# A change to a kernel

A Trainium2 kernel in Tile. Each change is traced through the code before it is run; then its result is given, and at the end why.

## The inputs

From the reference program:

~~~python
D_MODEL = 1024
BATCH = 1
SEQ = 2048
DEPTH = 1
HEAD_DIM = 64
N_MIXERS = 4
GROUP_WIDTH = D_MODEL // N_MIXERS
N_GROUP_HEADS = GROUP_WIDTH // HEAD_DIM
MIX_WIDTH = N_MIXERS * GROUP_WIDTH
N_IN_SLICES = 13
IN_WIDTH = N_IN_SLICES * GROUP_WIDTH
DILATED_PAIRS = ((128, 1), (512, 4), (2048, 16))
ATT_BLOCK = 128
SGU_CHUNK = 128
POOL_SIZES = (2, 4, 8, 16)
POOL_CH = GROUP_WIDTH // len(POOL_SIZES)
RET_CHUNK = 128
NORM_EPS = 1e-6
kernel_name = "hymba_hybrid_dilated_sgu_pool_retention"
_drawn_inputs = setup_inputs
def setup_inputs(seed: int = 0) -> dict:
    key = jax.random.key(seed)
    ks = jax.random.split(key, 12)
    f32 = jnp.float32
    nrm = lambda k, shape: jax.random.normal(k, shape, f32)
    return {
        "x": nrm(ks[0], (BATCH, SEQ, D_MODEL)),
        "pre_g": 1.0 + 0.05 * nrm(ks[1], (DEPTH, D_MODEL)),
        "w_in": nrm(ks[2], (DEPTH, D_MODEL, IN_WIDTH)) * D_MODEL ** -0.5,
        "sgu_g": 1.0 + 0.05 * nrm(ks[3], (DEPTH, GROUP_WIDTH)),
        "sgu_w": nrm(ks[4], (DEPTH, N_GROUP_HEADS, SGU_CHUNK, SGU_CHUNK)) * SGU_CHUNK ** -0.5,
        "sgu_b": 1.0 + 0.05 * nrm(ks[5], (DEPTH, N_GROUP_HEADS, SGU_CHUNK)),
        "pool_w": nrm(ks[6], (DEPTH, len(POOL_SIZES), POOL_CH, POOL_CH)) * POOL_CH ** -0.5,
        "pool_scale": 1.0 + 0.1 * nrm(ks[7], (DEPTH, GROUP_WIDTH)),
        "ret_g": 1.0 + 0.05 * nrm(ks[8], (DEPTH, GROUP_WIDTH)),
        "w_out": nrm(ks[9], (DEPTH, MIX_WIDTH, D_MODEL)) * MIX_WIDTH ** -0.5,
        "post_g": 1.0 + 0.05 * nrm(ks[10], (DEPTH, D_MODEL)),
    }
def setup_inputs(seed=0):
    import zlib
    import numpy as np
    out = dict(_drawn_inputs(seed))
    spreads = {}
    factors = {}
    for name, (base, spread) in spreads.items():
        noise = np.random.default_rng([zlib.crc32(name.encode()), seed]).standard_normal(out[name].shape)
        drawn = base * np.exp(spread * noise) if base else spread * noise
        out[name] = __import__('jax').numpy.asarray(drawn.astype(out[name].dtype))
    for name, factor in factors.items():
        out[name] = (out[name] * factor).astype(out[name].dtype)
    return out
~~~

## The kernel

This version passes the check below.

~~~python
from contextlib import ExitStack
import numpy as np
import concourse.bass as bass
import concourse.tile as tile
from concourse import mybir
from concourse._compat import with_exitstack
F32 = mybir.dt.float32
F32R = mybir.dt.float32r
I32 = mybir.dt.int32
AF = mybir.ActivationFunctionType
ALU = mybir.AluOpType
PSUM = bass.MemoryType.PSUM
DRAM = bass.MemoryType.DRAM
P = 128
SEQ = 2048
DM = 1024
KT = DM // P
GRP = 512
NG = SEQ // GRP
HALF = 1024
HD = 64
EPS = 1e-6
RSQRT_SEED = 0x5F3759DF
POOL_SIZES = (2, 4, 8, 16)
DILS = (1, 4, 16)
COL = {n: i * 256 for i, n in enumerate(
    ("aq", "ak", "av", "ag", "bu", "bv", "bg", "cx", "cg", "dq", "dk", "dv", "dg"))}
C_ID, C_DEC, C_ZETA, C_XI, C_CD, C_INVP, C_CNT, C_MIX = 0, 128, 640, 896, 1152, 1408, 1410, 1442
T_1, T_4, T_16, T_HEAD = 0, 256, 512, 640
MASKED = 1e30
def mix_constants():
    f = np.float32
    c = np.zeros((P, C_MIX), f)
    c[:, C_ID:C_ID + P] = np.eye(P, dtype=f)
    log_g = np.log(f(1.0) - np.exp2(f(-5.0) - np.arange(4, dtype=f))).astype(f)
    i = np.arange(P, dtype=f)
    diff = i[:, None] - i[None, :]
    scale = f(HD ** -0.5)
    for h in range(4):
        p, s = h // 2, h % 2
        dec = np.where(diff >= 0, np.exp(log_g[h] * np.maximum(diff, f(0.0))), f(0.0)).astype(f)
        o = C_DEC + (s * 2 + p) * P
        c[:, o:o + P] = dec.T * scale
        c[:, C_ZETA + h * HD:C_ZETA + (h + 1) * HD] = (np.exp(log_g[h] * (P - 1 - i)).astype(f) * scale)[:, None]
        rows = slice(s * HD, (s + 1) * HD)
        c[rows, C_XI + p * P:C_XI + (p + 1) * P] = np.exp(log_g[h] * (i + 1)).astype(f)[None, :]
        c[rows, C_CD + p * P:C_CD + (p + 1) * P] = np.exp(log_g[h] * f(P)).astype(f)
        c[rows, C_INVP + p] = f(1.0) / f(POOL_SIZES[h])
        t = np.arange(16)
        c[rows, C_CNT + p * 16:C_CNT + (p + 1) * 16] = f(1.0) / np.minimum(t + 1, POOL_SIZES[h]).astype(f)
    return c
def attention_tables():
    f = np.float32
    tab = np.zeros((P, 4, T_HEAD), f)
    pos = np.arange(P)
    p1 = 16 * (pos % 8) + pos // 8
    p4 = 4 * (pos % 32) + pos // 32
    k1 = np.concatenate([p1, P + p1])
    k4 = np.concatenate([np.concatenate([np.arange(32) * 4 + m, P + np.arange(32) * 4 + m]) for m in range(4)])
    slopes = np.exp2(f(-8.0) * (np.arange(4, dtype=f) + f(1.0)) / f(4.0)).astype(f)
    for h in range(4):
        for off, qi, ki, dil in ((T_1, p1, k1, 1), (T_4, p4, k4, 4), (T_16, pos, P + pos, 16)):
            dist = qi[:, None] + P - ki[None, :]
            band = (dist >= 0) & (dist <= P)
            tab[:, h, off:off + len(ki)] = np.where(band, -slopes[h] * f(HD ** 0.5) * (dist * dil).astype(f), f(-MASKED))
    return tab.reshape(P, 4 * T_HEAD)
@with_exitstack
def hymba(ctx: ExitStack, tc: tile.TileContext, x, pre_g, w_in, sgu_g, sgu_w, sgu_b, pool_w,
          pool_scale, ret_g, w_out, post_g, cmix, catt, out, dbg=None, npart=8):
    nc = tc.nc
    V, A, G, T, D = nc.vector, nc.scalar, nc.gpsimd, nc.tensor, nc.sync
    def r32(ap):
        return ap.bitcast(F32)
    def mm(o, lhsT, rhs, start, stop):
        T.matmul(o, lhsT, rhs, start=start, stop=stop, skip_group_check=True)
    def transpose(o, i, n=P):
        T.transpose(o, i, ident[:n, :n])
    cp = ctx.enter_context(tc.tile_pool(name="const", bufs=1))
    big = ctx.enter_context(tc.tile_pool(name="big", bufs=4))
    small = ctx.enter_context(tc.tile_pool(name="small", bufs=4))
    acc = ctx.enter_context(tc.tile_pool(name="acc", bufs=2, space=PSUM))
    dram = ctx.enter_context(tc.tile_pool(name="dram", bufs=1, space=DRAM))
    def scratch(name, shape):
        if dbg is not None and name in dbg:
            return dbg[name]
        return dram.tile(shape, F32, name=name)
    qk_d = [[scratch(f"qk{t}{e}", [2, P, SEQ]) for e in range(2)] for t in range(2)]
    v_d = scratch("vd", [4, SEQ, 2 * HD])
    ag_d = [scratch(f"agd{e}", [P, SEQ]) for e in range(2)]
    y_d = [[scratch(f"yd{g}_{e}", [P, 2, GRP]) for e in range(8)] for g in range(NG)]
    part_d = scratch("partd", [SEQ, DM])
    st_d = [scratch(f"std{p}", [2, 2, 3, SEQ]) for p in range(2)]
    f_d = [scratch(f"fd{p}", [2, 3, SEQ]) for p in range(2)]
    ident = cp.tile([P, P], F32, name="ident")
    def rsqrt(o, v, n):
        sh = small.tile([P, 16], I32, tag="rs_i", name="rs_i")[:, :n]
        V.tensor_scalar(sh, v.bitcast(I32), 1, None, ALU.arith_shift_right)
        yi = small.tile([P, 16], I32, tag="rs_y", name="rs_y")[:, :n]
        V.tensor_scalar(yi, sh, -1, RSQRT_SEED, ALU.mult, ALU.add)
        nh = small.tile([P, 16], F32, tag="rs_h", name="rs_h")[:, :n]
        V.tensor_scalar(nh, v, -0.5, None, ALU.mult)
        y = yi.bitcast(F32)
        for it in range(3):
            t = small.tile([P, 16], F32, tag="rs_t", name="rs_t")[:, :n]
            V.tensor_tensor(t, y, y, ALU.mult)
            V.tensor_tensor(t, t, nh, ALU.mult)
            y2 = o if it == 2 else small.tile([P, 16], F32, tag="rs_n", name="rs_n")[:, :n]
            V.scalar_tensor_tensor(y2, t, 1.5, y, ALU.add, ALU.mult)
            y = y2
    with ExitStack() as c1:
        k1 = c1.enter_context(tc.tile_pool(name="k1", bufs=1))
        p1 = c1.enter_context(tc.tile_pool(name="p1", bufs=1, reuse_waits="tile"))
        ps1 = c1.enter_context(tc.tile_pool(name="ps1", bufs=2, space=PSUM, reuse_waits="tile"))
        cm = k1.tile([P, C_MIX - P], F32, name="cm")
        pre_b = k1.tile([P, DM], F32, name="pre_b")
        D.dma_start(ident, cmix[:, :P])
        D.dma_start(pre_b, pre_g[0].partition_broadcast(P))
        dec = cm[:, C_DEC - P:C_ZETA - P].rearrange("j (s p i) -> j s p i", s=2, p=2)
        zeta = cm[:, C_ZETA - P:C_XI - P]
        xi = cm[:, C_XI - P:C_CD - P].rearrange("q (p i) -> q p i", p=2)
        cd = cm[:, C_CD - P:C_INVP - P].rearrange("q (p i) -> q p i", p=2)
        invp = cm[:, C_INVP - P:C_CNT - P]
        cnt = cm[:, C_CNT - P:C_MIX - P].rearrange("q (p t) -> q p t", p=2)
        wsT = k1.tile([P, 4, P], F32, name="wsT")
        b_bc = k1.tile([P, 2, P], F32, name="b_bc")
        ret_b = k1.tile([P, 256], F32, name="ret_b")
        pw = k1.tile([P, 2, P], F32, name="pw")
        cols = k1.tile([P, 2, 2], F32, name="cols")
        sg_col, sc_col = cols[:, 0], cols[:, 1]
        def load_tables():
            D.dma_start(cm, cmix[:, P:])
            D.dma_start(ret_b, ret_g[0].partition_broadcast(P))
            with nc.allow_non_contiguous_dma(reason="512 scalars"):
                D.dma_start(sg_col, sgu_g[0].rearrange("(e p) -> p e", p=P))
                D.dma_start(sc_col, pool_scale[0].rearrange("(e p) -> p e", p=P))
            G.memset(pw, 0.0)
            for h in range(4):
                p, s = h // 2, h % 2
                rows = slice(s * HD, (s + 1) * HD)
                D.dma_start(pw[rows, p, rows], pool_w[0, h])
                D.dma_start(b_bc[rows, p], sgu_b[0, h].partition_broadcast(HD))
            ws = p1.tile([P, 4, P], F32, tag="w2", bufs=W2, name="ws")
            D.dma_start(ws, sgu_w[0].rearrange("g t s -> t g s"))
            for h in range(4):
                pt = ps1.tile([P, 512], F32, tag="pt", bufs=2, name="ps_ws")
                transpose(pt[:, :P], ws[:, h])
                V.tensor_copy(wsT[:, h], pt[:, :P])
                G.affine_select(wsT[:, h], wsT[:, h], [[1, P]], ALU.is_ge, 0.0, base=0, channel_multiplier=-1)
        W2 = 6
        hT = {}
        def prologue(g, step):
            hh = big.tile([P, KT, GRP], F32R, tag="big", name=f"hh{g}")
            hl = big.tile([P, KT, GRP], F32R, tag="big", name=f"hl{g}")
            hT[g] = (hh, hl)
            for t0 in range(0, 4, step):
                xts, ss = [], small.tile([P, 16], F32, tag="ss", name="ss")[:, :step]
                for j in range(step):
                    xt = p1.tile([P, DM], F32, tag="xt", bufs=2, name="xt")
                    t = g * 4 + t0 + j
                    D.dma_start(xt, x[0, t * P:(t + 1) * P])
                    tt = slice((t0 + j) * P, (t0 + j + 1) * P)
                    A.activation(hl[:, :, tt], xt.rearrange("p (k d) -> p k d", k=KT), AF.Square,
                                 accum_out=ss[:, j:j + 1])
                    xts.append(xt)
                rstd = small.tile([P, 16], F32, tag="rstd", name="rstd")[:, :step]
                V.tensor_scalar(ss, ss, 1.0 / DM, EPS, ALU.mult, ALU.add)
                rsqrt(rstd, ss, step)
                for j in range(step):
                    xs = xts[j]
                    V.scalar_tensor_tensor(xs, xs, rstd[:, j:j + 1], pre_b, ALU.mult, ALU.mult)
                    tt = slice((t0 + j) * P, (t0 + j + 1) * P)
                    for kh in range(2):
                        pt = ps1.tile([P, 4, P], F32, tag="pt", bufs=2, name="ps_x")
                        for k in range(4):
                            transpose(pt[:, k], xs[:, (kh * 4 + k) * P:(kh * 4 + k + 1) * P])
                        ks = slice(kh * 4, kh * 4 + 4)
                        A.activation(hh[:, ks, tt], pt, AF.Copy)
                        V.tensor_tensor(hl[:, ks, tt], pt, r32(hh[:, ks, tt]), ALU.subtract)
        w_src = w_in[0].rearrange("(k p) e -> p k e", p=P)
        def weights(col, n):
            w = p1.tile([P, 2, KT, n], F32R, tag=f"w{n}", bufs=3 if n == P else 1, name=f"w{n}")
            kc = KT * P // n
            for k in range(0, KT, kc):
                raw = p1.tile([P, kc, n], F32, tag="raw", bufs=2, name="raw")
                D.dma_start(raw, w_src[:, k:k + kc, col:col + n])
                A.activation(w[:, 0, k:k + kc], raw, AF.Copy)
                V.tensor_tensor(w[:, 1, k:k + kc], raw, r32(w[:, 0, k:k + kc]), ALU.subtract)
            return w
        def proj_t(w, g):
            ps = acc.tile([P, GRP], F32, tag="acc", name="ps_t")
            hh, hl = hT[g]
            for k in range(KT):
                mm(ps, w[:, 0, k], hh[:, k], k == 0, False)
                mm(ps, w[:, 0, k], hl[:, k], False, False)
                mm(ps, w[:, 1, k], hh[:, k], False, k == KT - 1)
            return ps
        def proj_m(w, g, t2):
            ps = acc.tile([P, 2, 256], F32, tag="acc", name="ps_m")
            hh, hl = hT[g]
            for j in range(2):
                tt = slice((t2 * 2 + j) * P, (t2 * 2 + j + 1) * P)
                for k in range(KT):
                    mm(ps[:, j], hh[:, k, tt], w[:, 0, k], k == 0, False)
                    mm(ps[:, j], hh[:, k, tt], w[:, 1, k], False, False)
                    mm(ps[:, j], hl[:, k, tt], w[:, 0, k], False, k == KT - 1)
            return ps
        def w2(name, dt=F32):
            return p1.tile([P, GRP], dt, tag="w2", bufs=W2, name=name)
        def blocked(ap):
            return ap.rearrange("p (b i r) -> p b r i", b=4, r=16)
        def emit_y(y, e, g):
            ys = p1.tile([P, 2, GRP], F32R, tag="ys", bufs=2, name="ys")
            A.activation(ys[:, 0], y, AF.Copy)
            G.tensor_tensor(ys[:, 1], y, r32(ys[:, 0]), ALU.subtract)
            D.dma_start(y_d[g][e], r32(ys))
        def a_values(gs):
            w = weights(COL["av"], 256)
            for g in gs:
                for t2 in range(2):
                    ps = proj_m(w, g, t2).rearrange("p j (h d) -> p j h d", h=4)
                    vt = p1.tile([P, 2, 4, 2, HD], F32R, tag="ys", bufs=2, name="vt")
                    A.activation(vt[:, :, :, 0], ps, AF.Copy)
                    V.tensor_tensor(vt[:, :, :, 1], ps, r32(vt[:, :, :, 0]), ALU.subtract)
                    for j in range(2):
                        t = g * 4 + t2 * 2 + j
                        D.dma_start(v_d[:, t * P:(t + 1) * P].rearrange("h t d -> t h d"),
                                    r32(vt[:, j]).rearrange("p h l d -> p h (l d)"))
        def a_qk(which, e, gs):
            w = weights(COL["aq" if which == 0 else "ak"] + e * P, P)
            for g in gs:
                ps = blocked(proj_t(w, g))
                hi, lo = w2("qk_hi", F32R), w2("qk_lo", F32R)
                hi_b, lo_b = (z.rearrange("p (b r i) -> p b r i", b=4, r=16) for z in (hi, lo))
                A.activation(hi_b, ps, AF.Copy)
                V.tensor_tensor(lo_b, ps, r32(hi_b), ALU.subtract)
                D.dma_start(qk_d[which][e][0, :, g * GRP:(g + 1) * GRP], r32(hi))
                D.dma_start(qk_d[which][e][1, :, g * GRP:(g + 1) * GRP], r32(lo))
        def a_gate(e, gs):
            w = weights(COL["ag"] + e * P, P)
            for g in gs:
                sg = w2("ag_s")
                A.activation(sg.rearrange("p (b r i) -> p b r i", b=4, r=16), blocked(proj_t(w, g)), AF.Silu)
                D.dma_start(ag_d[e][:, g * GRP:(g + 1) * GRP], sg)
        def b_values(gs):
            w = weights(COL["bv"], 256)
            vn = p1.tile([P, 8, 256], F32, tag="hold", bufs=4, name="vn")
            mv = small.tile([P, 8, 2], F32, tag="lnmv", name="lnmv")
            for gi, g in enumerate(gs):
                for t2 in range(2):
                    ps = proj_m(w, g, t2)
                    c = gi * 4 + t2 * 2
                    A.activation(vn[:, c:c + 2], ps, AF.Copy)
                    for j in range(2):
                        st = small.tile([P, 6], F32, tag="lnst", name="lnst")
                        V.bn_stats(st, vn[:, c + j])
                        V.bn_aggr(mv[:, c + j], st)
            var = small.tile([P, 16], F32, tag="lnv", name="lnv")[:, :8]
            rstd = small.tile([P, 16], F32, tag="lnr", name="lnr")[:, :8]
            V.tensor_scalar(var, mv[:, :, 1], 1.0, EPS, ALU.mult, ALU.add)
            rsqrt(rstd, var, 8)
            for c in range(8):
                V.tensor_scalar(vn[:, c], vn[:, c], mv[:, c, 0:1], rstd[:, c:c + 1], ALU.subtract, ALU.mult)
            return vn
        def b_mix(vn, e, gs):
            wu = weights(COL["bu"] + e * P, P)
            t1s = []
            for gi, g in enumerate(gs):
                pm = ps1.tile([P, 4, P], F32, tag="br", bufs=4, name="ps_mix")
                for c in range(4):
                    for s in range(2):
                        h = 2 * e + s
                        mm(pm[s * HD:(s + 1) * HD, c], vn[:, gi * 4 + c, h * HD:(h + 1) * HD], wsT[:, h],
                           c == 0, c == 3)
                t1 = w2("b_t1")
                V.scalar_tensor_tensor(t1.rearrange("p (c t) -> p c t", c=4), pm, sg_col[:, e:e + 1],
                                       b_bc[:, e:e + 1].broadcast_to([P, 4, P]), ALU.mult, ALU.add)
                pu = proj_t(wu, g)
                V.tensor_tensor(t1, pu, t1, ALU.mult)
                t1s.append(t1)
            wg = weights(COL["bg"] + e * P, P)
            for g, t1 in zip(gs, t1s):
                sg = w2("b_sg")
                A.activation(sg, proj_t(wg, g), AF.Silu)
                G.tensor_tensor(t1, t1, sg, ALU.mult)
                emit_y(t1, 2 + e, g)
        halo = [None, None]
        def c_mix(e, gs):
            wx = weights(COL["cx"] + e * P, P)
            pcs = []
            for g in gs:
                xc = p1.tile([P, 16 + GRP], F32, tag="cx", bufs=1, name="c_x")
                if g == 0:
                    G.memset(xc[:, :16], 0.0)
                else:
                    G.tensor_copy(xc[:, :16], halo[e])
                A.activation(xc[:, 16:], proj_t(wx, g), AF.Copy)
                if g + 1 < NG:
                    halo[e] = small.tile([P, 16], F32, tag="halo", bufs=3, name="halo")
                    G.tensor_copy(halo[e], xc[:, GRP:])
                s_ = p1.tile([P, 16 + GRP], F32, tag="cs", bufs=2, name="c_s")
                G.tensor_tensor(s_[:, 1:], xc[:, 1:], xc[:, :-1], ALU.add)
                sums = s_
                lead, w_ = 1, 2
                top = 4 if e == 0 else 16
                while w_ < top:
                    n_ = p1.tile([P, 16 + GRP], F32, tag="cs", bufs=2, name="c_s")
                    lead += w_
                    last = 2 * w_ == top
                    rows = slice(HD, P) if last else slice(0, P)
                    G.tensor_tensor(n_[rows, lead:], sums[rows, lead:], sums[rows, lead - w_:-w_], ALU.add)
                    if last:
                        G.tensor_copy(n_[:HD, 16:], sums[:HD, 16:])
                    sums, w_ = n_, 2 * w_
                pl = w2("c_pl")
                V.scalar_tensor_tensor(pl, sums[:, 16:], invp[:, e:e + 1], xc[:, 16:], ALU.mult, ALU.subtract)
                if g == 0:
                    G.tensor_tensor(sums[:, 16:32], sums[:, 16:32], cnt[:, e], ALU.mult)
                    G.tensor_tensor(pl[:, :16], sums[:, 16:32], xc[:, 16:32], ALU.subtract)
                pc = ps1.tile([P, GRP], F32, tag="br", bufs=4, name="ps_c")
                mm(pc, pw[:, e], pl, True, True)
                pcs.append(pc)
            wg = weights(COL["cg"] + e * P, P)
            for g, pc in zip(gs, pcs):
                sg = w2("c_sg")
                A.activation(sg, proj_t(wg, g), AF.Silu)
                y = w2("c_y")
                V.scalar_tensor_tensor(y, pc, sc_col[:, e:e + 1], sg, ALU.mult, ALU.mult)
                emit_y(y, 4 + e, g)
        state = [None]
        def d_qk(which, gs, dst):
            for e in range(2):
                w = weights(COL["dq" if which == 0 else "dk"] + e * P, P)
                for gi, g in enumerate(gs):
                    ps = proj_t(w, g)
                    o = dst[:, e, gi * GRP:(gi + 1) * GRP]
                    if which == 0:
                        A.activation(o, ps, AF.Copy)
                    else:
                        V.tensor_copy(o, ps)
        def d_vg(which, gs, dst):
            w = weights(COL["dv" if which == 0 else "dg"], 256)
            for gi, g in enumerate(gs):
                for t2 in range(2):
                    ps = proj_m(w, g, t2)
                    o = dst[:, gi * 4 + t2 * 2:gi * 4 + t2 * 2 + 2]
                    A.activation(o, ps, AF.Copy if which == 0 else AF.Silu)
                    if which == 1:
                        G.tensor_tensor(o, o, ret_b.unsqueeze(1).broadcast_to([P, 2, 256]), ALU.mult)
        def d_chunks(gs, q, k, v, sg):
            for gi, g in enumerate(gs):
                of = p1.tile([P, 4, 4, HD], F32, tag="of", bufs=1, name="d_of")
                mv = small.tile([P, 16, 2], F32, tag="dmv", name="dmv")
                for c in range(4):
                    n = gi * 4 + c
                    tt = slice(n * P, (n + 1) * P)
                    if state[0] is None:
                        state[0] = p1.tile([P, 2, P], F32, tag="st", bufs=2, name="d_st")
                        G.memset(state[0], 0.0)
                    st = state[0]
                    qx = p1.tile([P, 2, P], F32, tag="qx", bufs=1, name="d_qx")
                    G.tensor_tensor(qx, q[:, :, tt], xi, ALU.mult)
                    it = w2("d_in").rearrange("j (s p i) -> j s p i", s=2, p=2)
                    for s in range(2):
                        pi = ps1.tile([P, 2, P], F32, tag="br", bufs=4, name="ps_in")
                        rows = slice(s * HD, (s + 1) * HD)
                        for p in range(2):
                            mm(pi[:, p], k[rows, p, tt], q[rows, p, tt], True, True)
                        V.tensor_tensor(it[:, s], pi, dec[:, s], ALU.mult)
                    pk = ps1.tile([P, 2, P], F32, tag="br", bufs=4, name="ps_k")
                    for p in range(2):
                        transpose(pk[:, p], k[:, p, tt])
                    kz = p1.tile([P, 256], F32, tag="kz", bufs=1, name="d_kz")
                    V.tensor_tensor(kz, pk.rearrange("j p d -> j (p d)"), zeta, ALU.mult)
                    po = ps1.tile([P, 256], F32, tag="br", bufs=4, name="ps_of")
                    for p in range(2):
                        mm(po[:, p * P:(p + 1) * P], qx[:, p], st[:, p], p == 0, False)
                    for h in range(4):
                        hs = slice(h * HD, (h + 1) * HD)
                        mm(po[:, hs], it[:, h % 2, h // 2], v[:, n, hs], False, h == 3)
                    A.activation(of[:, c], po.rearrange("i (h e) -> i h e", h=4), AF.Copy)
                    for h in range(4):
                        bs = small.tile([P, 6], F32, tag="dbs", name="dbs")
                        V.bn_stats(bs, of[:, c, h])
                        V.bn_aggr(mv[:, c * 4 + h], bs)
                    if g * 4 + c < 15:
                        pv = ps1.tile([P, 2, HD], F32, tag="br", bufs=4, name="ps_kv")
                        for h in range(4):
                            hs = slice(h * HD, (h + 1) * HD)
                            mm(pv[(h % 2) * HD:(h % 2 + 1) * HD, h // 2], kz[:, hs], v[:, n, hs], h < 2, h >= 2)
                        ns = p1.tile([P, 2, P], F32, tag="st", bufs=2, name="d_st")
                        G.tensor_tensor(ns, st, cd, ALU.mult)
                        for s in range(2):
                            rows = slice(s * HD, (s + 1) * HD)
                            V.tensor_tensor(ns[rows, :, rows], pv[rows], ns[rows, :, rows], ALU.add)
                        state[0] = ns
                var = small.tile([P, 16], F32, tag="dvar", name="dvar")
                rstd = small.tile([P, 16], F32, tag="drs", name="drs")
                V.tensor_scalar(var, mv[:, :, 1], 1.0, EPS, ALU.mult, ALU.add)
                rsqrt(rstd, var, 16)
                for c in range(4):
                    for h in range(4):
                        u = c * 4 + h
                        V.tensor_scalar(of[:, c, h], of[:, c, h], mv[:, u, 0:1], rstd[:, u:u + 1],
                                        ALU.subtract, ALU.mult)
                ofv = of.rearrange("i c h e -> i c (h e)")
                G.tensor_tensor(ofv, ofv, sg[:, gi * 4:gi * 4 + 4], ALU.mult)
                for e in range(2):
                    py = ps1.tile([P, GRP], F32, tag="br", bufs=4, name="ps_yd")
                    for c in range(4):
                        transpose(py[:, c * P:(c + 1) * P], ofv[:, c, e * P:(e + 1) * P])
                    ys = p1.tile([P, 2, GRP], F32R, tag="ys", bufs=2, name="ys")
                    A.activation(ys[:, 0], py, AF.Copy)
                    V.tensor_tensor(ys[:, 1], py, r32(ys[:, 0]), ALU.subtract)
                    D.dma_start(y_d[g][6 + e], r32(ys))
        for half in range(2):
            gs = (half * 2, half * 2 + 1)
            for g in gs:
                prologue(g, 1 if g == 0 else 2)
                if g == 0:
                    w_first = None
            a_values(gs)
            if half == 0:
                load_tables()
            dq = p1.tile([P, 2, HALF], F32, tag="hold", bufs=4, name="d_q")
            dk = p1.tile([P, 2, HALF], F32, tag="hold", bufs=4, name="d_k")
            d_qk(0, gs, dq)
            d_qk(1, gs, dk)
            dv = p1.tile([P, 8, 256], F32, tag="hold", bufs=4, name="d_v")
            d_vg(0, gs, dv)
            for e in range(2):
                a_qk(0, e, gs)
            dg = p1.tile([P, 8, 256], F32, tag="hold", bufs=4, name="d_g")
            d_vg(1, gs, dg)
            d_chunks(gs, dq, dk, dv, dg)
            for e in range(2):
                a_qk(1, e, gs)
            vn = b_values(gs)
            for e in range(2):
                a_gate(e, gs)
            for e in range(2):
                b_mix(vn, e, gs)
            for e in range(2):
                c_mix(e, gs)
    p2 = ctx.enter_context(tc.tile_pool(name="p2", bufs=1, reuse_waits="tile"))
    ps2 = ctx.enter_context(tc.tile_pool(name="ps2", bufs=2, space=PSUM, reuse_waits="tile"))
    post_b = p2.tile([P, DM], F32, name="post_b")
    D.dma_start(post_b, post_g[0].partition_broadcast(P))
    wo_src = w_out[0].rearrange("(e p) d -> p e d", p=P)
    wo = {}
    def out_weights(i):
        hi = big.tile([P, 4, DM], F32R, tag="big", name=f"wo_hi{i}")
        lo = big.tile([P, 4, DM], F32R, tag="big", name=f"wo_lo{i}")
        for e in range(4):
            raw = p2.tile([P, DM], F32, tag="z", bufs=3, name="wo_raw")
            D.dma_start(raw, wo_src[:, i * 4 + e])
            A.activation(hi[:, e], raw, AF.Copy)
            G.tensor_tensor(lo[:, e], raw, r32(hi[:, e]), ALU.subtract)
            wo[i * 4 + e] = (hi[:, e], lo[:, e])
    def attention(p):
        o = p2.tile([P, 3, SEQ], F32, tag="o", bufs=1, name="att_o")
        st = p2.tile([P, 2, 96], F32, tag="stat", bufs=2, name="att_st")
        k2b = p2.tile([P, SEQ], F32R, tag="m8", bufs=6, name="k2b")
        for s in range(2):
            rows = slice(s * HD, (s + 1) * HD)
            D.dma_start(r32(k2b[rows]), qk_d[1][p][1, rows])
        for s in range(2):
            h = 2 * p + s
            rows = slice(s * HD, (s + 1) * HD)
            other = slice((1 - s) * HD, (2 - s) * HD)
            q2 = p2.tile([P, SEQ], F32R, tag="m8", bufs=6, name="q2")
            k2a = p2.tile([P, SEQ], F32R, tag="m8", bufs=6, name="k2a")
            D.dma_start(r32(q2[rows]), qk_d[0][p][0, rows])
            D.dma_start(r32(q2[other]), qk_d[0][p][1, rows])
            for z in (rows, other):
                D.dma_start(r32(k2a[z]), qk_d[1][p][0, rows])
            tab = p2.tile([P, T_HEAD], F32, tag="tab", bufs=2, name="tab")
            D.dma_start(tab, catt[:, h * T_HEAD:(h + 1) * T_HEAD])
            for b, dil in enumerate(DILS):
                vt = p2.tile([P, 16, 2 * HD], F32R, tag="m8", bufs=6, name="att_v")
                if dil == 1:
                    for n4 in range(16):
                        pass
                    src = v_d[h].rearrange("(n i r) d -> r i n d", r=16, i=8)
                    for r in range(16):
                        D.dma_start(r32(vt[r * 8:(r + 1) * 8]), src[r])
                elif dil == 4:
                    src = v_d[h].rearrange("(j i m c) d -> j m i c d", j=4, m=4, c=4)
                    for j in range(4):
                        for m in range(4):
                            D.dma_start(r32(vt[m * 32:(m + 1) * 32, j * 4:j * 4 + 4]), src[j, m])
                else:
                    D.dma_start(r32(vt), v_d[h].rearrange("(i r) d -> i r d", r=16))
                qb = q2
                if dil != 1:
                    qb = p2.tile([P, SEQ], F32R, tag="m8", bufs=6, name="q2b")
                    if dil == 4:
                        src, dst = (z.rearrange(pat, j=4, w=4, m=4, c=4) for z, pat in (
                            (q2, "p (j w m c i) -> p c m j w i"), (qb, "p (j c m w i) -> p c m j w i")))
                        for c in range(4):
                            for m in range(4):
                                V.tensor_copy(dst[:, c, m], r32(src[:, c, m]))
                    else:
                        V.tensor_copy(qb.rearrange("p (r w i) -> p r w i", r=16, i=8),
                                      r32(q2).rearrange("p (w r i) -> p r w i", r=16, i=8))
                branch(p, s, b, dil, qb, k2a, k2b, vt, tab, o, st)
        combine(p, o, st)
    def branch(p, s, b, dil, q2, k2a, k2b, vt, tab, o, st):
        rows = slice(s * HD, (s + 1) * HD)
        other = slice((1 - s) * HD, (2 - s) * HD)
        if dil == 1:
            chains = [range(16)]
        elif dil == 4:
            chains = [[j * 4 + c for j in range(4)] for c in range(4)]
        else:
            chains = [[r] for r in range(16)]
        def qv(t, n):
            if dil == 1:
                return t[:, n * P:(n + 1) * P]
            if dil == 4:
                j, c = n // 4, n % 4
                return t.rearrange("p (w m c i) -> p c m w i", m=4, c=4, i=8)[:, c, :, j * 4:(j + 1) * 4]
            return t.rearrange("p (w r i) -> p r w i", r=16, i=8)[:, n]
        def kv(t, n, prev):
            if not prev:
                return qv(t, n)
            if dil == 1:
                return t[:, (n - 1) * P:(n + 1) * P]
            j, c = n // 4, n % 4
            return t.rearrange("p (w m c i) -> p c m w i", m=4, c=4, i=8)[:, c, :, (j - 1) * 4:(j + 1) * 4]
        t1 = tab[:, T_1:T_4]
        t4 = tab[:, T_4:T_16]
        t16 = tab[:, T_16:T_HEAD]
        def cur(t):
            return t[:, P:] if dil == 1 else t.rearrange("p (m w i) -> p m w i", m=4, w=2)[:, :, 1]
        def probs(n, prev):
            w = 256 if prev else P
            ps = ps2.tile([P, 256], F32, tag="s", bufs=2, name="ps_s")[:, :w]
            mm(ps, q2[:, n * P:(n + 1) * P], kv(k2a, n, prev), True, False)
            mm(ps, q2[rows, n * P:(n + 1) * P], kv(k2b[rows], n, prev), False, True)
            sc = p2.tile([P, 256], F32, tag="sc", bufs=3, name="att_s")[:, :w]
            pr = p2.tile([P, 256], F32, tag="pr", bufs=4, name="att_p")[:, :w]
            col = (b * 2 + s) * 16 + n
            if dil == 16:
                bias = t16
            elif prev:
                bias = t1 if dil == 1 else t4
            else:
                bias = cur(t1 if dil == 1 else t4)
            if dil == 4 and not prev:
                i0, o0 = (z.rearrange("p (m i) -> p m i", m=4) for z in (ps, sc))
            else:
                i0, o0 = ps, sc
            V.tensor_tensor_reduce(out=o0, in0=i0, in1=bias, scale=-(HD ** -0.5), scalar=3e38, op0=ALU.add, op1=ALU.min,
                                   accum_out=st[:, 0, col:col + 1])
            pi, po_ = sc, pr
            if dil == 4 and prev:
                pi = sc.rearrange("p (m w i) -> p w m i", m=4, w=2)
                po_ = pr.rearrange("p (w m i) -> p w m i", m=4, w=2)
            A.activation(po_, pi, AF.Exp, bias=st[:, 0, col:col + 1], scale=-1.0,
                         accum_out=st[:, 1, col:col + 1])
            return pr
        def finish(po, n4):
            tmp = p2.tile([P, GRP], F32, tag="ot", bufs=1, name="att_t")
            A.activation(tmp[rows], po[other], AF.Copy)
            if dil == 1:
                dst = o[rows, b, n4[0] * P:(n4[0] + 4) * P]
                V.tensor_tensor(dst, po[rows], tmp[rows], ALU.add)
                return
            if dil == 4:
                dst = o[rows, b].rearrange("p (j w m c i) -> p c j m w i", j=4, w=4, m=4, c=4)[:, n4[0] % 4]
                for j in range(4):
                    i0, i1 = (z[rows, j * P:(j + 1) * P].rearrange("p (m w i) -> p m w i", m=4, w=4)
                              for z in (po, tmp))
                    V.tensor_tensor(dst[:, j], i0, i1, ALU.add)
                return
            dst = o[rows, b].rearrange("p (w r i) -> p r w i", r=16, i=8)[:, n4[0]:n4[0] + 4]
            i0, i1 = (z[rows].rearrange("p (r w i) -> p r w i", r=4, i=8) for z in (po, tmp))
            V.tensor_tensor(dst, i0, i1, ALU.add)
        if dil == 16:
            for r0 in range(0, 16, 4):
                po = ps2.tile([P, GRP], F32, tag="o", bufs=2, name="ps_o")
                pt = ps2.tile([P, GRP], F32, tag="t", bufs=2, name="ps_pt")
                for j in range(4):
                    transpose(pt[:, j * P:(j + 1) * P], probs(r0 + j, False))
                hi = p2.tile([P, GRP], F32R, tag="pthi", bufs=2, name="pt_hi")
                lo = p2.tile([P, GRP], F32R, tag="ptlo", bufs=2, name="pt_lo")
                A.activation(hi, pt, AF.Copy)
                V.tensor_tensor(lo, pt, r32(hi), ALU.subtract)
                for j in range(4):
                    js = slice(j * P, (j + 1) * P)
                    mm(po[:, js], vt[:, r0 + j], hi[:, js], j == 0, False)
                    mm(po[:, js], vt[:, r0 + j], lo[:, js], False, j == 3)
                finish(po, list(range(r0, r0 + 4)))
            return
        for chain in chains:
            pr = {}
            po = {}
            def get(i):
                if i < len(chain) and i not in pr:
                    pr[i] = probs(chain[i], i > 0)
            def bank(i):
                if i // 4 not in po:
                    po[i // 4] = ps2.tile([P, GRP], F32, tag="o", bufs=2, name="ps_o")
                    return po[i // 4], True
                return po[i // 4], False
            for i0 in range(0, len(chain), 2):
                for i in (i0, i0 + 1, i0 + 2):
                    get(i)
                pt = ps2.tile([P, GRP], F32, tag="t", bufs=2, name="ps_pt")
                wd = 512 if i0 + 2 < len(chain) else 384
                for j in range(2):
                    own = pr[i0 + j]
                    transpose(pt[:, j * 256:j * 256 + P], own[:, P:] if i0 + j else own)
                    if i0 + j + 1 < len(chain):
                        transpose(pt[:, j * 256 + P:(j + 1) * 256], pr[i0 + j + 1][:, :P])
                hi = p2.tile([P, GRP], F32R, tag="pthi", bufs=2, name="pt_hi")[:, :wd]
                lo = p2.tile([P, GRP], F32R, tag="ptlo", bufs=2, name="pt_lo")[:, :wd]
                A.activation(hi, pt[:, :wd], AF.Copy)
                V.tensor_tensor(lo, pt[:, :wd], r32(hi), ALU.subtract)
                for j in range(2):
                    i = i0 + j
                    vb = vt[:, chain[i]]
                    more = i + 1 < len(chain)
                    if more and i % 4 != 3:
                        bk, first = bank(i)
                        cs = slice((i % 4) * P, (i % 4 + 2) * P)
                        mm(bk[:, cs], vb, hi[:, j * 256:(j + 1) * 256], first, False)
                        mm(bk[:, cs], vb, lo[:, j * 256:(j + 1) * 256], False, False)
                    else:
                        bk, first = bank(i)
                        cs = slice((i % 4) * P, (i % 4 + 1) * P)
                        mm(bk[:, cs], vb, hi[:, j * 256:j * 256 + P], first, False)
                        mm(bk[:, cs], vb, lo[:, j * 256:j * 256 + P], False, True)
                        if more:
                            bk, first = bank(i + 1)
                            mm(bk[:, :P], vb, hi[:, j * 256 + P:(j + 1) * 256], True, False)
                            mm(bk[:, :P], vb, lo[:, j * 256 + P:(j + 1) * 256], False, False)
                    if i % 4 == 3:
                        finish(po.pop(i // 4), chain[i - 3:i + 1])
    def combine(p, o, st):
        for stat in range(2):
            pt = ps2.tile([P, GRP], F32, tag="t", bufs=2, name="ps_st")
            transpose(pt[:96, :P], st[:, stat])
            sT = p2.tile([96, P], F32, tag="sT", bufs=2, name="sT")
            V.tensor_copy(sT[:32], pt[:32, :P])
            V.tensor_copy(sT[32:64].rearrange("q (w m i) -> q m w i", w=4, m=4),
                          pt[32:64, :P].rearrange("q (m w i) -> q m w i", w=4, m=4))
            V.tensor_copy(sT[64:], pt[64:96, :P])
            for s in range(2):
                for b, dil in enumerate(DILS):
                    r0 = (b * 2 + s) * 16
                    dst = st_d[p][stat, s, b]
                    if dil == 1:
                        D.dma_start(dst.rearrange("(n q) -> n q", n=16), sT[r0:r0 + 16])
                    elif dil == 4:
                        for j in range(4):
                            D.dma_start(dst.rearrange("(j k c i) -> j c k i", j=4, k=16, c=4)[j],
                                        sT[r0 + j * 4:r0 + j * 4 + 4].rearrange("c (k i) -> c k i", i=8))
                    else:
                        D.dma_start(dst.rearrange("(w r i) -> r w i", r=16, i=8),
                                    sT[r0:r0 + 16].rearrange("r (w i) -> r w i", i=8))
        for s in range(2):
            sv = p2.tile([P, 2, 3, 16], F32, tag="sv", bufs=2, name="sv")
            for stat in range(2):
                D.dma_start(sv[:, stat], st_d[p][stat, s].rearrange("b (q f) -> q b f", f=16))
            nm = small.tile([P, 16], F32, tag="nm", name="nm")
            V.tensor_tensor(nm, sv[:, 0, 0], sv[:, 0, 1], ALU.min)
            V.tensor_tensor(nm, nm, sv[:, 0, 2], ALU.min)
            df = small.tile([P, 3, 16], F32, tag="df", name="df")
            V.tensor_tensor(df, sv[:, 0], nm.unsqueeze(1).broadcast_to([P, 3, 16]), ALU.subtract)
            ew = small.tile([P, 3, 16], F32, tag="ew", name="ew")
            A.activation(ew, df, AF.Exp, scale=-1.0)
            V.tensor_tensor(df, ew, sv[:, 1], ALU.mult)
            V.tensor_tensor(nm, df[:, 0], df[:, 1], ALU.add)
            V.tensor_tensor(nm, nm, df[:, 2], ALU.add)
            V.reciprocal(nm, nm)
            V.tensor_tensor(ew, ew, nm.unsqueeze(1).broadcast_to([P, 3, 16]), ALU.mult)
            D.dma_start(f_d[p][s].rearrange("b (q f) -> q b f", f=16), ew)
        for g in range(NG):
            cs = slice(g * GRP, (g + 1) * GRP)
            fb = p2.tile([P, 3, GRP], F32, tag="fb", bufs=1, name="fb")
            for s in range(2):
                D.dma_start(fb[s * HD:(s + 1) * HD], f_d[p][s, :, cs].partition_broadcast(HD))
            sg = p2.tile([P, GRP], F32, tag="sga", bufs=1, name="sga")
            D.dma_start(sg, ag_d[p][:, cs])
            G.tensor_tensor(fb[:, 1], fb[:, 1], o[:, 1, cs], ALU.mult)
            G.tensor_tensor(fb[:, 2], fb[:, 2], o[:, 2, cs], ALU.mult)
            V.tensor_tensor(fb[:, 0], fb[:, 0], o[:, 0, cs], ALU.mult)
            V.tensor_tensor(fb[:, 0], fb[:, 0], fb[:, 1], ALU.add)
            V.tensor_tensor(fb[:, 0], fb[:, 0], fb[:, 2], ALU.add)
            y = p2.tile([P, GRP], F32, tag="ya", bufs=1, name="ya")
            V.tensor_tensor(y.rearrange("p (n i r) -> p n r i", n=4, r=16),
                            fb[:, 0].rearrange("p (n r i) -> p n r i", n=4, r=16),
                            sg.rearrange("p (n r i) -> p n r i", n=4, r=16), ALU.mult)
            ys = p2.tile([P, 2, GRP], F32R, tag="z", bufs=3, name="ysa")
            A.activation(ys[:, 0], y, AF.Copy)
            G.tensor_tensor(ys[:, 1], y, r32(ys[:, 0]), ALU.subtract)
            D.dma_start(y_d[g][p], r32(ys))
    def out_proj(t, es):
        g, tt = t // 4, slice((t % 4) * P, (t % 4 + 1) * P)
        yt = {}
        for es_, n in (((2, 3, 4, 5, 6, 7), 6), ((0, 1), 2)):
            if es_[0] in es:
                t_ = p2.tile([P, n, 2, P], F32R, tag=f"yt{n}", bufs=1, name=f"yt{n}")
                for i, e in enumerate(es_):
                    D.dma_start(r32(t_[:, i]), y_d[g][e][:, :, tt])
                    yt[e] = t_[:, i]
        res = []
        for n in range(2):
            ps = acc.tile([P, GRP], F32, tag="acc", name="ps_out")
            ns = slice(n * GRP, (n + 1) * GRP)
            for i, e in enumerate(es):
                hi, lo = wo[e]
                mm(ps, yt[e][:, 0], hi[:, ns], i == 0, False)
                mm(ps, yt[e][:, 0], lo[:, ns], False, False)
                mm(ps, yt[e][:, 1], hi[:, ns], False, i == len(es) - 1)
            res.append(ps)
        return res
    def partial(t):
        z = p2.tile([P, DM], F32, tag="z", bufs=3, name="z")
        for n, ps in enumerate(out_proj(t, (2, 3, 4, 5, 6, 7))):
            A.activation(z[:, n * GRP:(n + 1) * GRP], ps, AF.Copy)
        D.dma_start(part_d[t * P:(t + 1) * P], z)
    def final(t, have):
        z = p2.tile([P, DM], F32, tag="z", bufs=3, name="z")
        if have:
            D.dma_start(z, part_d[t * P:(t + 1) * P])
        for n, ps in enumerate(out_proj(t, (0, 1) if have else (2, 3, 4, 5, 6, 7, 0, 1))):
            ns = slice(n * GRP, (n + 1) * GRP)
            if have:
                V.tensor_tensor(z[:, ns], ps, z[:, ns], ALU.add)
            else:
                A.activation(z[:, ns], ps, AF.Copy)
        xr = p2.tile([P, DM], F32, tag="xr", bufs=1, name="xr")
        D.dma_start(xr, x[0, t * P:(t + 1) * P])
        ss = small.tile([P, 16], F32, tag="ss2", name="ss2")[:, :1]
        sq = p2.tile([P, DM], F32, tag="fb", bufs=1, name="sq")
        A.activation(sq, z, AF.Square, accum_out=ss)
        V.tensor_scalar(ss, ss, 1.0 / DM, EPS, ALU.mult, ALU.add)
        rstd = small.tile([P, 16], F32, tag="rstd2", name="rstd2")[:, :1]
        rsqrt(rstd, ss, 1)
        V.scalar_tensor_tensor(z, z, rstd, post_b, ALU.mult, ALU.mult)
        G.tensor_tensor(z, z, xr, ALU.add)
        D.dma_start(out[0, t * P:(t + 1) * P], z)
    out_weights(1)
    out_weights(0)
    for p in range(2):
        attention(p)
    for t in range(npart):
        partial(t)
    for t in range(SEQ // P):
        final(t, t < npart)
_INS = ["x", "pre_g", "w_in", "sgu_g", "sgu_w", "sgu_b", "pool_w", "pool_scale", "ret_g", "w_out", "post_g"]
_OUTS = [((1, SEQ, DM), "float32")]
def kernel(**inputs):
    import concourse.bacc as _bacc
    from concourse.bass_utils import run_bass_kernel_spmd as _run
    nc = _bacc.Bacc("TRN2", target_bir_lowering=False, num_devices=1)
    arrays, args = {}, []
    named = [(n, np.ascontiguousarray(inputs[n])) for n in _INS]
    named += [("cmix", mix_constants()), ("catt", attention_tables())]
    for name, a in named:
        arrays[f"in_{name}_dram"] = a
        args.append(nc.dram_tensor(f"in_{name}_dram", a.shape, mybir.dt.from_np(a.dtype), kind="ExternalInput").ap())
    for i, (shape, dtype) in enumerate(_OUTS):
        args.append(nc.dram_tensor(f"out_{i}_dram", shape, mybir.dt.from_np(np.dtype(dtype)),
                                   kind="ExternalOutput").ap())
    with tile.TileContext(nc) as tc:
        hymba(tc, *args)
    r = _run(nc, [arrays], core_ids=[0])
    return r.results[0]["out_0_dram"]
~~~

## The check

Each version is built for the chip and then run in the instruction-level simulator with its race detector on. The run must end, and the outputs must be finite and agree with the reference within bounds. A version can fail by a data race, a semaphore race, a deadlock, NaN or inf, wrong values, a read of memory that it has not written, or a refusal by the build. The simulator fills memory that was never written with NaN and refuses most reads of bytes that still belong to an earlier tile. Tile gives a tile its slot at its first write; tiles of one tag take their slots in the order in which the code first writes them, while other ready work may be reordered; a deadlock over slots is found when the kernel is built.

## Change 1, to the kernel above

~~~diff
--- before.py
+++ after.py
@@ -451,7 +451,7 @@
         hi = big.tile([P, 4, DM], F32R, tag="big", name=f"wo_hi{i}")
         lo = big.tile([P, 4, DM], F32R, tag="big", name=f"wo_lo{i}")
         for e in range(4):
-            raw = p2.tile([P, DM], F32, tag="z", bufs=3, name="wo_raw")
+            raw = p2.tile([P, DM], F32, tag="z", bufs=2, name="wo_raw")
             D.dma_start(raw, wo_src[:, i * 4 + e])
             A.activation(hi[:, e], raw, AF.Copy)
             G.tensor_tensor(lo[:, e], raw, r32(hi[:, e]), ALU.subtract)
@@ -537,7 +537,7 @@
             ps = ps2.tile([P, 256], F32, tag="s", bufs=2, name="ps_s")[:, :w]
             mm(ps, q2[:, n * P:(n + 1) * P], kv(k2a, n, prev), True, False)
             mm(ps, q2[rows, n * P:(n + 1) * P], kv(k2b[rows], n, prev), False, True)
-            sc = p2.tile([P, 256], F32, tag="sc", bufs=3, name="att_s")[:, :w]
+            sc = p2.tile([P, 256], F32, tag="sc", bufs=2, name="att_s")[:, :w]
             pr = p2.tile([P, 256], F32, tag="pr", bufs=4, name="att_p")[:, :w]
             col = (b * 2 + s) * 16 + n
             if dil == 16:
@@ -692,7 +692,7 @@
             V.tensor_tensor(y.rearrange("p (n i r) -> p n r i", n=4, r=16),
                             fb[:, 0].rearrange("p (n r i) -> p n r i", n=4, r=16),
                             sg.rearrange("p (n r i) -> p n r i", n=4, r=16), ALU.mult)
-            ys = p2.tile([P, 2, GRP], F32R, tag="z", bufs=3, name="ysa")
+            ys = p2.tile([P, 2, GRP], F32R, tag="ysa", bufs=1, name="ysa")
             A.activation(ys[:, 0], y, AF.Copy)
             G.tensor_tensor(ys[:, 1], y, r32(ys[:, 0]), ALU.subtract)
             D.dma_start(y_d[g][p], r32(ys))
@@ -717,12 +717,12 @@
             res.append(ps)
         return res
     def partial(t):
-        z = p2.tile([P, DM], F32, tag="z", bufs=3, name="z")
+        z = p2.tile([P, DM], F32, tag="z", bufs=2, name="z")
         for n, ps in enumerate(out_proj(t, (2, 3, 4, 5, 6, 7))):
             A.activation(z[:, n * GRP:(n + 1) * GRP], ps, AF.Copy)
         D.dma_start(part_d[t * P:(t + 1) * P], z)
     def final(t, have):
-        z = p2.tile([P, DM], F32, tag="z", bufs=3, name="z")
+        z = p2.tile([P, DM], F32, tag="z", bufs=2, name="z")
         if have:
             D.dma_start(z, part_d[t * P:(t + 1) * P])
         for n, ps in enumerate(out_proj(t, (0, 1) if have else (2, 3, 4, 5, 6, 7, 0, 1))):
@@ -734,7 +734,7 @@
         xr = p2.tile([P, DM], F32, tag="xr", bufs=1, name="xr")
         D.dma_start(xr, x[0, t * P:(t + 1) * P])
         ss = small.tile([P, 16], F32, tag="ss2", name="ss2")[:, :1]
-        sq = p2.tile([P, DM], F32, tag="fb", bufs=1, name="sq")
+        sq = p2.tile([P, DM], mybir.dt.bfloat16, tag="sq", bufs=1, name="sq")
         A.activation(sq, z, AF.Square, accum_out=ss)
         V.tensor_scalar(ss, ss, 1.0 / DM, EPS, ALU.mult, ALU.add)
         rstd = small.tile([P, 16], F32, tag="rstd2", name="rstd2")[:, :1]
~~~

### Trace

1. Hunks in order.
 - `out_weights`: `wo_raw`, tag "z", 3 slots to 2.
 - `probs`: `att_s`, tag "sc", 3 to 2.
 - `combine`: `ysa` leaves "z" for its own tag "ysa", one slot, same shape and dtype.
 - `partial` and `final`: `z`, 3 to 2, so all remaining users of "z" agree on 2.
 - `final`: `sq` leaves "fb" for a new tag "sq", bf16, one slot.
 - No PSUM bank or index changes.

2. Space in p2, bytes per partition, after the change.
 - post_b 4096, z 8192, o 24576, stat 1536, m8 49152: 87552.
 - tab 5120, sc 2048, pr 4096, ot 2048, pthi and ptlo 8192: 109056.
 - sT 1024, sv 768, fb 6144, sga 2048, ya 2048: 121088.
 - ysa 4096, yt6 6144, yt2 2048, xr 4096, sq 2048: 139520.
 - The net growth is -4096 - 1024 + 4096 + 2048 = +1024.

3. Outer pools: ident 512, big 4 x 16384 = 65536. In small, the four-slot tags sum to 1536 per slot, so 6144, plus halo 192: 6336. The total is 139520 + 72384 = 211904. The Trainium skill's SBUF page gives about 208 KiB usable, about 212,800, which leaves about 900.

4. Is that margin real? The first phase gives a cross-check.
 - k1: cm 5280 padded, pre_b 4096, wsT 2048, b_bc, ret_b and pw 3072, cols 32: 14528.
 - p1: w2 12288, xt 8192, w128 24576, w256 16384, raw 8192, ys 8192, hold 32768, cx 2112, cs 4224, st 2048, qx 1024, of 4096, kz 1024: 125120.
 - Together they are 139648, above the new p2's 139520. k1 and p1 close with `c1` before p2 opens, and that phase is built in the passing kernel. The new p2 therefore fits in the room already proven.

5. "z" with two slots in `out_weights`: trip e=0 takes slot 0, e=1 slot 1, and e=2 needs slot 0 back. Its readers are `A.activation(hi[:, e], raw, AF.Copy)` and the G subtract. Neither needs a later raw. The `hi` and `lo` tiles take all four "big" slots over i=1 and i=0, waiting only on phase 1 readers of hh and hl. Trip 8 behaves the same way.

6. "z" in `partial` and `final`: does z of t need z of t+1? In `partial`, two activations fill z and one DMA empties it. For t=0, 1, 2 the third waits only for the DMA of t=0. In `final`, the part_d load is the first write, and the slot is released by `D.dma_start(out[0, ...], z)`. Between these stand out_proj (yt2, acc with 2 slots and two results live), xr and sq, all taken in code order and drained by the same trip. At t=8 the first write moves to the activation after out_proj; its acc tiles both drain into the same z. No cycle arises.

7. "sc" with two slots: `get` calls probs for up to three chunks before a transpose. Would three sc be live? Each sc is written by tensor_tensor_reduce and last read by `A.activation(po_, pi, AF.Exp, ...)` inside the same probs call. The third waits for the first exp, which needs only a pr slot. Live pr tiles at i0=2 are indices 2, 3 and 4, and older ones are freed by earlier transposes; four slots suffice. For dil 16, one pr is consumed per call.

8. "ysa" with one slot: at g=0 A fills half 0, G fills half 1, and the DMA reads both. At g=1 A's write waits for that DMA. y, also one slot, is read by A and G and then freed. Through g=3 and into p=1 the chain is linear. Leaving "z" also removes its interleaving with wo_raw.

9. sq: `A.activation(sq, z, AF.Square, accum_out=ss)` writes bf16 to SBUF, and the Trainium skill's activation-table page lets bf16 or fp32 operands work and says the accumulator adds fp32 results. ss stays F32, so the sum of squares keeps its precision. sq has no reader. Even if squares were rounded before adding, 1024 independent relative errors near 2^-9 would move the mean by about 1e-4, and rstd by half that. A builder complaint about low precision would concern the accumulating output, which is F32.

10. "fb" now holds only [P, 3, GRP] tiles of 6144 bytes, as its maximum was before. Both s rows are loaded by DMA before G and V use them, so no unwritten bytes are read.

11. Every slot reduction drains forward and the space total fits. The riskiest new access is the bf16 square output with its accumulator, closed by `ss` being a slice of an F32 tile and by sq never being read. The next risk is the 1 KiB growth, closed by phase 1's larger total. The forecast is a pass.

Verdict before the run: it passes the check (chance of passing: 90 in 100).

### Result

The version passed the check.

## Why change 1 passed

A near version deadlocked:

~~~text
DeadlockException: Deadlock detected!
Tile sq_9617 (needed by I-9618, InstActivation from kernel.py::738) is waiting for a slot of tag 'sq' (without tag= or offset=, a tile's tag is its name) of pool 'p2' (bufs=1); all of that tag's slots are held by xr_9614.
Tile z_9695 (needed by I-9696, InstDMACopy from kernel.py::727) is waiting for a slot of tag 'z' (without tag= or offset=, a tile's tag is its name) of pool 'p2' (bufs=2); all of that tag's slots are held by z_9593, z_9644.
[cut]
~~~

From that version to this one:

~~~diff
--- before.py
+++ after.py
@@ -538,5 +538,5 @@
             mm(ps, q2[:, n * P:(n + 1) * P], kv(k2a, n, prev), True, False)
             mm(ps, q2[rows, n * P:(n + 1) * P], kv(k2b[rows], n, prev), False, True)
-            sc = p2.tile([P, 256], F32, tag="sc", bufs=3, name="att_s")[:, :w]
+            sc = p2.tile([P, 256], F32, tag="sc", bufs=2, name="att_s")[:, :w]
             pr = p2.tile([P, 256], F32, tag="pr", bufs=4, name="att_p")[:, :w]
             col = (b * 2 + s) * 16 + n
@@ -732,8 +732,8 @@
             else:
                 A.activation(z[:, ns], ps, AF.Copy)
-        xr = p2.tile([P, DM], F32, tag="sq", bufs=1, name="xr")
+        xr = p2.tile([P, DM], F32, tag="xr", bufs=1, name="xr")
         D.dma_start(xr, x[0, t * P:(t + 1) * P])
         ss = small.tile([P, 16], F32, tag="ss2", name="ss2")[:, :1]
-        sq = p2.tile([P, DM], F32, tag="sq", bufs=1, name="sq")
+        sq = p2.tile([P, DM], mybir.dt.bfloat16, tag="sq", bufs=1, name="sq")
         A.activation(sq, z, AF.Square, accum_out=ss)
         V.tensor_scalar(ss, ss, 1.0 / DM, EPS, ALU.mult, ALU.add)
~~~

The place that could most easily have broken is `final`, where two tiles are live together. `xr` is filled by `D.dma_start(xr, ...)`, and its last reader is `G.tensor_tensor(z, z, xr, ALU.add)`. Before that add, `z` must be scaled by `rstd`, which comes from `ss`, the accumulator of `A.activation(sq, z, AF.Square, accum_out=ss)`. So `sq` must get a slot while `xr` still holds its own.

`tag="xr", bufs=1` and `tag="sq", bufs=1` give each tile its own slot.

The near version put both under "sq" with one slot. Its message says `sq_9617` waits on a slot held by `xr_9614`. By the code, `xr` is released only after work that needs `sq`, which is a cycle. `z_9695`, the load in `final`, waits behind `z_9593` and `z_9644`. That is likely a consequence, since two "z" slots pass here.

The rule, from the code and the message, is that a one-slot tag cannot hold a tile whose last use depends on a later tile of that tag. The bf16 type and the "sc" count also differ between the versions, but the message names neither.

The trace in hindsight. Recounting gives 139520 bytes for p2, 1024 of growth, 211904 in total and 139648 for the first phase, as written.

Step 6 came nearest the deciding point: it lists "xr and sq, all taken in code order and drained by the same trip". It never sets out that `xr` outlives `sq`'s allocation, so separate tags are what keep this safe, and taking slots in order would not be enough alone. Step 11 ranked the bf16 output and the space growth as the main risks and left this one out.

The pass settles, for the build and simulator, the space doubt, the two-slot "z" and "sc", the one-slot "ysa", and the bf16 `sq` with its F32 accumulator. Behaviour on a chip was not run.

To carry over. When a change moves a tile to another tag or cuts bufs, check for each pair sharing that tag whether the earlier tile's last reader depends on the later tile's first write; with one slot that pair deadlocks.
